# A change to a kernel

A Trainium2 kernel in raw Bass. Each change is traced through the code before it is run; then its result is given, and at the end why.

## The inputs

From the reference program:

~~~python
D_MODEL = 2048
BATCH = 1
SEQ = 256
DEPTH = 2
F32 = jnp.float32
ALPHA = (2.0 * DEPTH) ** 0.25
BETA = (8.0 * DEPTH) ** -0.25
RWKV_HEAD_DIM = 64
RWKV_DIM = D_MODEL // 2
RWKV_HEADS = RWKV_DIM // RWKV_HEAD_DIM
DECAY_LORA = 96
ICL_LORA = 96
GATE_LORA = 256
W_DECAY_SCALE = 0.606531
RWKV_GN_EPS = 64e-5
RWKV_SHIFT_COLS = 3 * RWKV_DIM + DECAY_LORA + ICL_LORA + GATE_LORA
GLA_HEADS = 4
GLA_VDIM = D_MODEL // 2
GLA_KDIM = GLA_VDIM // 2
GLA_DK = GLA_KDIM // GLA_HEADS
GLA_DV = GLA_VDIM // GLA_HEADS
GLA_GATE_LORA = 16
GLA_GATE_NORMALIZER = 16.0
GLA_CHUNK = 64
AB_IN = RWKV_SHIFT_COLS + 2 * GLA_KDIM + GLA_VDIM + GLA_GATE_LORA + GLA_VDIM
AB_OUT = RWKV_DIM + GLA_VDIM
DIFF_HEAD_DIM = 64
DIFF_V_DIM = 2 * DIFF_HEAD_DIM
DIFF_HEADS = D_MODEL // DIFF_V_DIM
DIFF_Q_DIM = DIFF_HEADS * 2 * DIFF_HEAD_DIM
DIFF_VDIM_TOT = DIFF_HEADS * DIFF_V_DIM
Q_BLOCK = 128
ROPE_THETA = 10000.0
D_FF = -(-(8 * D_MODEL) // (3 * 256)) * 256
N_EVEN = (DEPTH + 1) // 2
~~~

The reference program's inputs, by name, type and shape:

~~~text
x: float32 [1, 256, 2048]
c: float32 [1, 2048]
ada_w: float32 [2, 2, 2048, 6144]
ada_b: float32 [2, 2, 6144]
ln_g: float32 [2, 2, 2048]
ln_b: float32 [2, 2, 2048]
ffn_w_in: float32 [2, 2048, 11264]
ffn_w_out: float32 [2, 5632, 2048]
ab_w_in: float32 [1, 2048, 6608]
ab_w_out: float32 [1, 2048, 2048]
rwkv_mu: float32 [1, 3520]
rwkv_w0: float32 [1, 2, 1024]
rwkv_w_up: float32 [1, 2, 96, 1024]
rwkv_a0: float32 [1, 1024]
rwkv_a_up: float32 [1, 96, 1024]
rwkv_g_up: float32 [1, 256, 1024]
rwkv_k_k: float32 [1, 1024]
rwkv_k_a: float32 [1, 1024]
rwkv_r_k: float32 [1, 16, 64]
rwkv_gn_g: float32 [1, 1024]
rwkv_gn_b: float32 [1, 1024]
gla_gate_up: float32 [1, 2, 16, 512]
gla_gate_b: float32 [1, 2, 512]
gla_norm_g: float32 [1, 256]
diff_w_in: float32 [1, 2048, 6144]
diff_w_out: float32 [1, 2048, 2048]
diff_lambda: float32 [1, 4, 64]
diff_subln_g: float32 [1, 128]
~~~

## The kernel

This version passes the check below. Parts that the changes do not touch are left out, as marked.

~~~python
from contextlib import ExitStack
import numpy as np
import concourse.bass as bass
from concourse import mybir
ALU = mybir.AluOpType
ACT = mybir.ActivationFunctionType
F32 = mybir.dt.float32
F32R = mybir.dt.float32r
AX_X = mybir.AxisListType.X
P = 128
D = 2048
SEQ = 256
NT = SEQ // P
KT = D // P
W = 512
UK = 4
# ... lines 17 to 29 left out
DV = 256
# ... lines 31 to 36 left out
ABC = -(-Z // W)
# ... lines 38 to 45 left out
EPS = 1e-5
# ... lines 47 to 88 left out
def build_trunk(nc, x_in, c_in, ada_w, ada_b, ln_g, ln_b, ffn_w_in, ffn_w_out, ab_w_in, ab_w_out,
# ... lines 90 to 92 left out
    with ExitStack() as ctx:
        def sb(name, shape, dt=F32, stack=ctx):
            return stack.enter_context(nc.sbuf_tensor("s_" + name, shape, dt))
        def sem(name):
            return ctx.enter_context(nc.semaphore(name))
# ... lines 98 to 104 left out
        small = sb("small", [P, 96])
        folded = sb("folded", [P, 64])
        raw = sb("raw", [P, 4, UK, W])
# ... lines 108 to 130 left out
        wh = sb("wh", [P, 2, UK, W], F32R, stack=r2)
        wl = sb("wl", [P, 2, UK, W], F32R, stack=r2)
        hth = sb("hth", [P, KT, SEQ], F32R, stack=r2)
        htl = sb("htl", [P, KT, SEQ], F32R, stack=r2)
        htmp = sb("htmp", [P, 2, 2, SEQ], stack=r2)
# ... lines 136 to 212 left out
        pb = ctx.enter_context(nc.psum_tensor("pb", [P, 2, W], F32))
        py = ctx.enter_context(nc.psum_tensor("py", [P, 2, W], F32))
        pt = ctx.enter_context(nc.psum_tensor("pt", [P, 2, W], F32))
# ... lines 216 to 237 left out
        C_FFN0, C_DIFF, C_OUT1, C_FFN1 = 17, 17 + 33, 17 + 33 + 12, 17 + 33 + 16
# ... lines 239 to 266 left out
        hi_done = sem("hi_done")
        lo_done = sem("lo_done")
# ... lines 269 to 275 left out
        h_scaled = sem("h_scaled")
        h_hi = sem("h_hi")
        h_lo = sem("h_lo")
# ... lines 279 to 345 left out
        g_var = sem("g_var")
        g_rstd = sem("g_rstd")
        g_on = sem("g_on")
        g_oT = sem("g_oT")
        split_hi = sem("split_hi")
        split_lo = sem("split_lo")
# ... lines 352 to 357 stand in the diff
        x_scaled = sem("x_scaled")
        out_ready = sem("out_ready")
        pb_done = sem("pb_done")
        pb_free = sem("pb_free")
        py_done = sem("py_done")
        py_free = sem("py_free")
        gu_turned = sem("gu_turned")
        guh_ready = sem("guh_ready")
# ... lines 366 to 399 left out
        backs = ada_w.rearrange("a b (k p) (c n) -> (a b) k p c n", p=P, c=3)[:, :, :, 0:2, D // 2:D]
        parts = ada_w.rearrange("a b (k p) (c n) -> (a b) c k p n", p=P, c=3)
        def load_unit(sp, c, s, src, width=W, first=False):
            if not first:
                sp.wait_ge(lo_done, c * 4 + s + 1)
            sp.dma_start(raw[:, s, :, 0:width], src).then_inc(raw_in[s], 16)
        def load_part(sp, u, slot, src, split=False):
# ... lines 407 to 409 left out
            sp.dma_start(to, src).then_inc(wide_in[slot], 16)
        def high(act, c, s, width=W):
            act.wait_ge(raw_in[s], c * 16 + (16 * len(JOBS) + 16))
            act.wait_ge(unit_done, c * 4 + s + 1)
            act.activation(wh[:, s % 2, :, 0:width], raw[:, s, :, 0:width], ACT.Copy).then_inc(hi_done, 1)
        def low(dve, c, s, width=W):
# ... lines 416 to 421 stand in the diff
            sp.dma_start(raw[:, s], src).then_inc(raw_in[s], 16)
        def cond_unit(dve, j, s):
            for k in range(UK * s, UK * s + UK):
                i = k % UK
                if i == 0:
                    dve.wait_ge(raw_in[s], j * 16 + 16)
                if k < 2:
                    dve.wait_ge(ada_step, j * 17 + 1)
                    dve.tensor_scalar(acc[:, k % 2], raw[:, s, i], silu_c[:, k:k + 1], None,
                                      ALU.mult).then_inc(ada_step, 1)
                else:
                    dve.wait_ge(ada_step, j * 17 + k)
                    dve.scalar_tensor_tensor(acc[:, k % 2], raw[:, s, i], silu_c[:, k:k + 1],
                                             acc[:, k % 2], ALU.mult, ALU.add).then_inc(ada_step, 1)
        def cond_sum(dve, j, first=False):
            dve.wait_ge(ada_step, j * 17 + 17)
            if not first:
                dve.wait_ge(ada_cols, j)
            dve.tensor_tensor(asum[:], acc[:, 0], acc[:, 1], ALU.add).then_inc(ada_step, 1)
        def part_step(dve, u, half, slot, k, taken=None, frm=None):
            frm = adaw[:, slot] if frm is None else frm
            dve.wait_ge(wide_in[slot], half * 16 + 144)
            if isinstance(k, int) and k == 0:
                if taken is not None:
# ... lines 446 to 455 left out
        def part_cols(pe, g, bank=None):
            pe.wait_ge(ada_step, g * 16 + (PART_STEPS + 16))
            pe.wait_ge(ada_out, g + FIRST_JOBS)
            bank = pt[:, 1] if bank is None else bank
# ... lines 460 to 469 left out
        def diff_fold_turn(dve, half):
            dve.wait_ge(ada_step, 8 * 16 + (PART_STEPS + 16))
            dve.transpose(qkv[:, half, 5 * D // 2:3 * D], wide[:, half * D // 2:(half + 1) * D // 2])
        def diff_fold_sum(dve):
            dve.drain()
            for half in range(2):
                ins = dve.tensor_reduce(folded[:, 32 * half:32 * half + 32],
                                        qkv[:, half, 5 * D // 2:3 * D].rearrange("p (b i) -> p b i", i=32), AX_X, ALU.add)
            ins.then_inc(fold_ready, 1)
        def fold_cols(pe, g, n, bank=None):
            bank = pt[:, 1] if bank is None else bank
# ... lines 481 to 483 left out
        def fold_store(dve, g, bank=None):
            bank = pt[:, 1] if bank is None else bank
            dve.wait_ge(ada_cols, g + (FIRST_JOBS + 1))
            for b in range(4):
                r = slice(32 * b, 32 * b + 32)
                ins = dve.tensor_tensor(ada_flat[r, bass.ds(g * 16 + 32, 16)], bank[r, b:64:4],
                                        tab[r, bass.ds(g * 16 + (T_ADA + 32), 16)], ALU.add)
            ins.then_inc(ada_out, 1)
        def part_store(dve, g, bank=None):
            bank = pt[:, 1] if bank is None else bank
# ... lines 494 to 502 left out
        def cond_cols(pe, j, first=False, bank=None):
            pe.wait_ge(ada_step, j * 17 + 18)
            if not first:
                pe.wait_ge(ada_out, j)
            bank = pt[:, 1] if bank is None else bank
            for m in range(4):
                mm = pe.matmul(bank[:, m:m + 1], asum[:, m * P:(m + 1) * P], ones[:, 0:1], start=(m == 0),
                               stop=True, skip_group_check=True)
            mm.then_inc(ada_cols, 1)
        def cond_store(dve, j, bank=None):
            bank = pt[:, 1] if bank is None else bank
            at = JOBS[j] * 4
            dve.wait_ge(ada_cols, j + 1)
# ... lines 516 to 528 stand in the diff
                    o = bank[:, i, 0:width]
                    pe.matmul(o, a_hi, w_hi, start=start and k == 0, stop=False)
                    pe.matmul(o, a_hi, w_lo, start=False, stop=False)
# ... lines 532 to 580 stand in the diff
                act.activation(hth[:, k - 1], htmp[:, g % 2, 0], ACT.Copy).then_inc(h_hi, 1)
                if g == 3:
                    high(act, c, 2)
            if len(groups) == 8:
                high(act, c, 3)
        def factors_dve(dve, sub):
            dve.tensor_scalar(small[:, 0:16], ada[:, sub, 16:32], 1.0, None, ALU.add)
            dve.drain()
            if sub:
                g, b = T_LN_G + 16 * (sub - 1), T_LN_B + 16 * (sub - 1)
                dve.tensor_tensor(small[:, 16:32], small[:, 0:16], tab[:, b:b + 16], ALU.mult)
                dve.drain()
                dve.tensor_tensor(small[:, 16:32], small[:, 16:32], ada[:, sub, 0:16], ALU.add)
                dve.tensor_tensor(small[:, 0:16], small[:, 0:16], tab[:, g:g + 16], ALU.mult)
                dve.drain()
        def first_factors(dve, half):
            cols = slice(half * KT // 2, (half + 1) * KT // 2)
            dve.drain()
            dve.tensor_scalar(small[:, cols], ada[:, 0, KT + half * KT // 2:KT + (half + 1) * KT // 2], 1.0, None, ALU.add)
# ... lines 600 to 609 stand in the diff
                ins.then_inc(x_ready, 1)
            def scaled(g):
                k = 2 * g
# ... lines 613 to 619 stand in the diff
                dve.tensor_tensor(htl[:, 2 * g:2 * g + 2, :], htmp[:, g % 2],
                                  hth[:, 2 * g:2 * g + 2, :].bitcast(F32), ALU.subtract).then_inc(h_lo, 1)
            def two_groups(g):
                scaled(g)
                scaled(g + 1)
                lower(g)
                lower(g + 1)
            if part == 1:
                two_groups(4)
                return
            if part == 2:
                two_groups(6)
# ... lines 632 to 642 stand in the diff
            two_groups(4)
            low(dve, c, 2)
            two_groups(6)
            low(dve, c, 3)
        def split_act(act, call):
            for g in range(KT // 2):
                act.activation(hth[:, 2 * g:2 * g + 2], xf[:, 2 * g:2 * g + 2], ACT.Copy).then_inc(split_hi, 1)
        def split_dve(dve, call):
            for g in range(KT // 2):
                dve.wait_ge(split_hi, call * 8 + g + 1)
                dve.tensor_tensor(htl[:, 2 * g:2 * g + 2], xf[:, 2 * g:2 * g + 2],
                                  hth[:, 2 * g:2 * g + 2].bitcast(F32), ALU.subtract).then_inc(split_lo, 1)
        def gate_pe(pe, n, g, bank, late=False):
# ... lines 656 to 661 left out
            for m in range(4):
                k = 32 + 4 * g + m
                mm = pe.matmul(bank[:, m * P:(m + 1) * P], ada[:, n, k:k + 1].to_broadcast((P, P)), ident,
# ... lines 665 to 669 left out
        late_gates = (pt[:, 1], pb[:, 1], pa[:, 0], pa[:, 1])
# ... lines 671 to 675 left out
        stats = small[:, 40:88].rearrange("p (i c s) -> p i c s", i=NT, s=6)
        def end_block(dve, n, q):
            cols = slice(q * W, (q + 1) * W)
# ... lines 679 to 683 left out
            for i in range(NT):
                dve.tensor_tensor(ysum[:, i, cols], ysum[:, i, cols], gate_bc[:, cols], ALU.mult)
            dve.drain()
            for i in range(NT):
                dve.scalar_tensor_tensor(xt[:, i, cols], xt[:, i, cols], ALPHA, ysum[:, i, cols], ALU.mult, ALU.add)
            dve.drain()
            for i in range(NT):
                dve.bn_stats(stats[:, i, q], xt[:, i, cols])
        def end_last(dve, i, bank, free, scale):
            cols = slice(3 * W, 4 * W)
            dve.tensor_tensor(ysum[:, i, cols], bank, gate_bc[:, cols], ALU.mult).then_inc(free, 1)
            dve.drain()
            dve.scalar_tensor_tensor(xt[:, i, cols], xt[:, i, cols], scale, ysum[:, i, cols], ALU.mult, ALU.add)
            dve.drain()
            dve.bn_stats(stats[:, i, 3], xt[:, i, cols])
        def end_dve(dve, n):
            dve.drain()
            for i in range(NT):
                dve.bn_aggr(small[:, 88 + 2 * i:90 + 2 * i], stats[:, i].rearrange("p c s -> p (c s)"))
            dve.drain()
            for i in range(NT):
                ins = dve.tensor_scalar(small[:, 34 + i:35 + i], small[:, 89 + 2 * i:90 + 2 * i], EPS, None, ALU.add)
            ins.then_inc(end_var, 1)
            if n == 0:
                part_store(dve, 2)
# ... lines 709 to 718 stand in the diff
            pool.sem_inc(passed, 1)
            quarters = [(i, slice(q * W, (q + 1) * W)) for q in range(4) for i in range(NT)]
            for i, cols in quarters:
                pool.tensor_tensor(xt[:, i, cols], xt[:, i, cols], lng[:, cols], ALU.mult)
            pool.drain()
            for i, cols in quarters:
                pool.tensor_tensor(xt[:, i, cols], xt[:, i, cols], lnb[:, cols], ALU.add)
            pool.drain().then_inc(x_scaled, 1)
        def out_sp(sp, c0, wv, first=0):
            for q in range(first, 4):
                for s in range(4):
                    load_unit(sp, c0 + q, s, wv[s, :, :, q * W:(q + 1) * W])
        def out_act(act, c0, n0, n, ahead=0):
            end_load(act, n)
            for q in range(4):
                for s in range(4):
# ... lines 735 to 742 left out
                    if 0 <= g < 4:
                        gate_act(act, n, g, pb[:, g % 2])
        def out_dve(dve, c0, n0, n, ahead=0):
            for q in range(4):
                for s in range(4):
                    if q or s >= ahead:
                        low(dve, c0 + q, s)
# ... lines 750 to 758 left out
        def out_pe(pe, c0, n0, n, ready=None, last=None):
            def between(q, s):
                if last is not None and q == 0 and s == 0:
                    last()
                if last is not None and q == 0 and s == 2:
                    pe.wait_ge(head_done, GH)
                if 0 <= 4 * q + s - 1 < 4:
                    gate_pe(pe, n, 4 * q + s - 1, pb[:, (s - 1) % 2])
            for q in range(4):
                project(pe, c0 + q, n0 + q, (hth, htl), pa_done, pa_free, pa, ready=None if q else ready,
                        between=lambda s, q=q: between(q, s))
        def rotate(pool, b, half):
            x = qkv[:, :, b * W + half * 2 * P:b * W + (half + 1) * 2 * P].rearrange("p i (n c f) -> p i n c f", c=2, f=32)
            x1, x2 = x[:, :, :, 0], x[:, :, :, 1]
            t1, t2 = A_tmp[:, 0], A_tmp[:, 1]
            def wave(at):
                return cst[:, at:at + 32 * NT].rearrange("p (i f) -> p i f", f=32).unsqueeze(2).to_broadcast((P, NT, 4, 32))
# ... lines 776 to 781 left out
            pool.tensor_tensor(x1, x1, t2, ALU.subtract)
            pool.tensor_tensor(x2, x2, t1, ALU.add)
            pool.drain().then_inc(at_rot, 1)
        def at_pair_bank(m):
            return pb[:, m % 2]
        def ffn_sp(sp, c0, layer, u0, groups):
# ... lines 788 to 795 left out
            def step(g):
                for n in range(8):
                    load_unit(sp, g * 3 + (c0 - 1) + n // 4, n % 4, w_in[n // 4, bass.ds(g, 1), n % 4])
                    if g <= 2 * groups and n:
                        part(g, n - 1)
                for q in range(4):
                    load_unit(sp, g * 3 + (c0 + 1), q, w_out[bass.ds(g - 1, 1), q])
                    if g <= 2 * groups and g % 2 and q in (1, 2):
# ... lines 804 to 808 left out
        def ffn_act(act, c0, f, n_pa, n):
            def gate_up(c, g, first=False):
                for s in range(4 if first else 1, 4):
# ... lines 812 to 822 left out
            def turned(g):
                act.wait_ge(gu_turned, g + 1)
                act.activation(guh[:, 0:2].rearrange("p k t -> p (k t)"), pt[:, 0], ACT.Copy)
                act.activation(guh[:, 2:4].rearrange("p k t -> p (k t)"), pb[:, 0], ACT.Copy).then_inc(guh_ready, 1)
# ... lines 827 to 842 left out
        def ffn_dve(dve, c0, f, u0, n_end, p0):
            def product(i, c, g):
# ... lines 845 to 850 left out
                dve.tensor_tensor(gu[:, i], gu[:, i], pb[:, i], ALU.mult).then_inc(pb_free, 1)
            def add(c, q, u):
                for i in range(NT):
# ... lines 854 to 858 left out
                    dve.tensor_tensor(y, y, py[:, i], ALU.add).then_inc(py_free, 1)
            def lower(g):
# ... lines 861 to 863 left out
                dve.tensor_tensor(gul[:, 2:4].rearrange("p k t -> p (k t)"), pb[:, 0],
                                  guh[:, 2:4].rearrange("p k t -> p (k t)").bitcast(F32), ALU.subtract).then_inc(gul_ready, 1)
# ... lines 866 to 911 left out
            cols = slice(3 * W, 4 * W)
# ... lines 913 to 965 left out
        def block_of(q):
            half, n = divmod(q, 2 * ABC)
# ... lines 968 to 990 left out
        def _(sp):
            sp.dma_start(cst[:], consts).then_inc(const_in, 16)
            sp.wait_ge(rows_zero, 1)
            for col, src in vectors():
                tile = max(i for i in range(4) if TABS[i] <= col)
                r = col - TABS[tile]
                sp.dma_start(rows[r:r + src.shape[0], tile, 0:src.shape[1]], src).then_inc(rows_in, 16)
# ... lines 998 to 1002 left out
            for q in range(4 * ABC):
# ... lines 1004 to 1006 left out
                load_unit(sp, q // 4, q % 4, ab_w[s, :, :, c * W:c * W + width_of(c)], width_of(c), first=q < 4)
# ... lines 1008 to 1022 left out
            out_sp(sp, 13, ab_wo, first=1)
            ffn_sp(sp, C_FFN0, 0, 48, 5)
            dw = diff_w_in[0].rearrange("(s i p) n -> s p i n", p=P, i=UK)
            for u in range(48):
                j, g = BLOCKS[u // 4]
                load_unit(sp, u // 4 + C_DIFF, u % 4, dw[u % 4, :, :, j * D + g * W:j * D + (g + 1) * W])
# ... lines 1029 to 1037 left out
            ffn_sp(sp, C_FFN1, 1, 144, 1)
            out_v = out[0].rearrange("(i p) d -> p i d", p=P)
            for half in range(2):
                for i in range(NT):
                    sp.wait_ge(out_ready, 2 * half + i + 1)
                    cols = slice(half * D // 2, (half + 1) * D // 2)
                    sp.dma_start(out_v[:, i, cols], xt[:, i, cols]).then_inc(out_sem, 16)
            sp.wait_ge(out_sem, 64)
        @block.gpsimd
        def _(pool):
# ... lines 1048 to 1052 left out
            pool.memset(small[:, 95:96], -0.5)
            pool.drain().then_inc(bd_zero, 1)
            half_neg = small[:, 95:96]
            for c in range(PAIRS):
# ... lines 1057 to 1059 left out
                pool.tensor_tensor(small[:, 24:28], small[:, 16:20], half_neg.to_broadcast((P, NCH)),
                                   ALU.pow).then_inc(ys_rstd, 1)
            def gla_norm(h):
                pool.wait_ge(g_sq, h + 1)
                if h:
                    pool.wait_ge(g_on, h)
                pool.tensor_scalar(small[:, 28:30], small[:, 28:30], 1.0 / DV, EPS, ALU.mult, ALU.add)
                pool.drain()
# ... lines 1068 to 1077 stand in the diff
                pool.wait_ge(at_sq, m + 1)
                pool.tensor_scalar(s[:, :, 22:24], s[:, :, 20:22], 1.0 / P, EPS, ALU.mult, ALU.add)
                pool.drain()
                pool.tensor_tensor(s[:, :, 22:24], s[:, :, 22:24], half_neg.unsqueeze(1).to_broadcast((P, 2, NT)), ALU.pow)
                pool.drain()
                pool.tensor_tensor(s[:, :, 18:20], s[:, :, 22:24], s[:, :, 12:14], ALU.mult).then_inc(at_rstd, 1)
            def turned_block(b, between=None):
                pool.wait_ge(pa_free, 2 + 2 * (17 + FG + b + 1))
                pool.sem_inc(passed, 1)
                rotate(pool, b, 0)
                if between is not None:
                    norm(between)
                rotate(pool, b, 1)
            for b in TURNED[0:4]:
                turned_block(b)
            norm(0)
            turned_block(5, between=1)
            turned_block(6)
            norm(2)
            turned_block(8, between=3)
# ... lines 1098 to 1104 stand in the diff
        @block.scalar
        def _(act):
            act.wait_ge(tab_turned, 1)
            act.activation(tab[:], pa[:, 0, 0:T_N], ACT.Copy).then_inc(tab_copied, 1)
            act.wait_ge(tab_copied, 1)
            act.activation(silu_c[:], tab[:, T_C:T_C + KT], ACT.Silu).then_inc(silu_ready, 1)
            high(act, 0, 0)
            high(act, 0, 1)
            turn_act(act, 0, 0, range(0, 4))
            def rounded(q):
                high(act, q // 4, q % 4, width_of(block_of(q)[0]))
            for c in range(ABC):
                cols = slice(c * W, c * W + width_of(c))
# ... lines 1118 to 1120 left out
                act.activation(z[:, 0, cols], pa[:, 0, 0:width_of(c)], ACT.Copy).then_inc(front_free, 1)
                act.wait_ge(unit_done, 2 * c + 4)
                act.activation(z[:, 1, cols], pa[:, 1, 0:width_of(c)], ACT.Copy).then_inc(front_free, 1)
# ... lines 1124 to 1130 left out
            act.activation(R_pad[0:LORA, 0:2, 1:1 + SEQ], py[0:LORA, 0].rearrange("p (j t) -> p j t", t=SEQ), ACT.Copy)
            act.activation(R_pad[:, 2:4, 1:1 + SEQ], py[:, 1].rearrange("p (j t) -> p j t", t=SEQ),
# ... lines 1133 to 1150 left out
            def z_own(m):
                for j in range(3):
                    src = P1[:, j * SEQ:(j + 1) * SEQ] if j < 2 else P2[:, 0:SEQ]
                    ins = act.activation(R_zo[:, j], src, ACT.Identity, scale=omu[:, m + 8 * j:m + 8 * j + 1])
                ins.then_inc(zf_ready, 1)
            def decays(m):
# ... lines 1157 to 1159 left out
                for j in range(2):
                    ins = act.activation(R_lw[:, j], P3[:, j * SEQ:(j + 1) * SEQ], ACT.Sigmoid,
                                         bias=tab[:, T_W0 + 8 * j + m:T_W0 + 8 * j + m + 1])
                ins.then_inc(up_act, 1)
# ... lines 1164 to 1256 left out
            def gla_head(h):
                act.wait_ge(g_oT, h + 1)
                for j in range(2):
                    ins = act.activation(xf[:, 8 + 2 * h + j], G_turn[:, j * SEQ:(j + 1) * SEQ], ACT.Identity,
                                         scale=tab[:, T_NG + j:T_NG + j + 1])
                ins.then_inc(head_done, 1)
# ... lines 1263 to 1387 left out
            act.dma_start(xt[:], x_in[0].rearrange("(i p) d -> p i d", p=P)).then_inc(x_in_sem, 16)
            out_act(act, 13, 13, 0, ahead=2)
            high(act, C_FFN0, 0)
            high(act, C_FFN0, 1)
            turn_act(act, 1, C_FFN0)
            ffn_act(act, C_FFN0, 0, 17, 1)
# ... lines 1394 to 1400 stand in the diff
                    act.wait_ge(pa_done, 17 + FG + b + 1)
                    if b == 2:
                        act.wait_ge(x_scaled, 2)
                else:
                    act.wait_ge(unit_done, 4 * C_DIFF + 4 * b + 6)
                act.activation(qkv[:, i, b * W:(b + 1) * W], pa[:, i], ACT.Copy).then_inc(pa_free, 1)
            def out_evicted(q, i):
# ... lines 1408 to 1412 left out
                act.activation(ysum[:, i, q * W:(q + 1) * W], (py if q == 1 else pa)[:, i], ACT.Copy).then_inc(pa_free, 1)
            def turned_qk(h):
# ... lines 1415 to 1417 left out
                act.activation(A_qkT[:, h % 2].rearrange("p j t -> p (j t)"), pt[:, 0], ACT.Copy).then_inc(at_T, 1)
            def exps(h):
# ... lines 1420 to 1422 left out
                for c in range(2):
                    for i in range(NT):
                        m = 2 * c + i
                        act.activation(A_e[:, h % 2, c, i], py[:, c, i * SEQ:(i + 1) * SEQ], ACT.Exp,
                                       scale=0.125, bias=A_s[:, h, 4 + m:5 + m], accum_out=A_s[:, h, 8 + m:9 + m])
                act.drain().then_inc(at_exp, 1)
            def turned_p(m):
# ... lines 1430 to 1432 left out
                act.activation(A_pT[:, 0].rearrange("p k t -> p (k t)"), pt[:, 1], ACT.Copy)
# ... lines 1434 to 1443 left out
            def high_group(g):
                act.wait_ge(at_scaled, 2 * g + 2)
                b = BLOCKS.index((1, g))
                src = qkv[:, :, b * W:(b + 1) * W].rearrange("p i (j t) -> p j i t", t=P)
                act.activation(hth[:, 4 * g:4 * g + 4].rearrange("p j (i t) -> p j i t", t=P), src, ACT.Copy).then_inc(at_hi, 1)
            def high_pair(m):
                act.wait_ge(at_oT, m + 1)
                act.activation(hth[:, 2 * m:2 * m + 2].rearrange("p j t -> p (j t)"), at_pair_bank(m), ACT.Copy,
                               scale=small[:, 75:76]).then_inc(at_hi, 1)
            for w in range(3, UNITS + 16):
# ... lines 1454 to 1459 left out
                if o < 15:
                    high(act, C_DIFF + (w + 1) // 4 if o < -1 else C_OUT1 + (o + 1) // 4, (w + 1) % 4)
# ... lines 1462 to 1478 left out
                if 0 <= w - OUT_GATE - 1 < 4:
                    gate_act(act, 2, w - OUT_GATE - 1, pb[:, (w - OUT_GATE - 1) % 2])
# ... lines 1481 to 1484 left out
            high(act, C_FFN1, 0)
            high(act, C_FFN1, 1)
            turn_act(act, 3, C_FFN1)
            ffn_act(act, C_FFN1, FG, n_of[FG], 3)
        @block.vector
        def _(dve):
            dve.sem_inc(lo_done, 4)
            dve.sem_inc(ada_step, 1)
# ... lines 1493 to 1509 left out
            def back_sum(c, i):
                bank, cols = back_bank(c)[:, i, 0:width_of(c)], slice(c * W, c * W + width_of(c))
# ... lines 1512 to 1516 left out
                dve.tensor_tensor(z[:, i, cols], z[:, i, cols], bank, ALU.add).then_inc(back_free, 1)
# ... lines 1518 to 1541 left out
            for j in range(4):
                n = LORA if j < 2 else P
                ins = dve.scalar_tensor_tensor(R_lora[0:n, j], pad4[0:n, j, 1:1 + SEQ], omu[0:n, 24 + j:25 + j],
                                               R_lora[0:n, j], ALU.mult, ALU.add)
            ins.then_inc(lora_mixed, 1)
# ... lines 1547 to 1551 left out
            def mix(n):
# ... lines 1553 to 1556 left out
                for j in (1, 0, 2):
                    o = R_rk[:, j] if j < 2 else R_v[:, n % 2]
                    ins = dve.scalar_tensor_tensor(o, R_sh[:, j], hmu[:, n + 8 * j:n + 8 * j + 1], R_zo[:, j], ALU.mult, ALU.add)
                ins.then_inc(rkv_mixed, 1)
# ... lines 1561 to 1607 left out
            def first(n):
# ... lines 1609 to 1614 left out
                dve.tensor_tensor(R_W[:], R_C0[:], eye2.unsqueeze(1).to_broadcast((P, NU, CH)), ALU.add).then_inc(first_ready, 1)
# ... lines 1616 to 1631 left out
            def moments(c):
# ... lines 1633 to 1639 left out
                dve.tensor_scalar(small[:, 16:20], R_mv[:, :, 1], GN_EPS, None, ALU.add).then_inc(ys_var, 1)
            def normed(c):
                dve.wait_ge(ys_rstd, c + 1)
                for k in range(NCH):
                    ins = dve.tensor_scalar(R_yn[:, k], R_y[:, k], R_mv[:, k, 0:1], small[:, 24 + k:25 + k],
                                            ALU.subtract, ALU.mult)
                ins.then_inc(ybd_ready, 1)
# ... lines 1647 to 1653 left out
            def logits(h):
                dve.wait_ge(g_gate, h + 1)
                for d in range(2):
                    ins = dve.tensor_scalar(L_x[:, h, d], G_gate[h][:, d * SEQ:(d + 1) * SEQ],
                                            tab[:, T_GB + d * GH + h:T_GB + d * GH + h + 1], None, ALU.add)
                ins.then_inc(g_logit, 1)
                dve.drain()
                ins = dve.scalar_tensor_tensor(L_b[:, h], L_x[:, h], -1.0, L_x[:, h], ALU.mult, ALU.max)
                dve.drain()
                if h % 2:
                    ins.then_inc(g_x, 1)
                    x = L_x[:, h - 1:h + 1]
                    dve.tensor_scalar(x, x, 0.0, 1.0 / 16, ALU.min, ALU.mult)
            def logs(pair):
# ... lines 1668 to 1672 left out
                for h in range(2):
                    dve.tensor_tensor_scan(b[:, h, 0], reset, x[:, h, 0], 0.0, ALU.mult, ALU.add)
                    ins = dve.tensor_tensor_scan(b[:, h, 1][:, ::-1], reset, x[:, h, 1][:, ::-1], 0.0, ALU.mult, ALU.add)
                ins.then_inc(g_logs, 1)
# ... lines 1677 to 1688 left out
            def attended(h):
                dve.wait_ge(g_att, h + 1)
                for d in range(2):
                    mask = cst[:, C_GLA + d * P:C_GLA + (d + 1) * P].unsqueeze(1).to_broadcast((P, NT, P))
                    ins = dve.scalar_tensor_tensor(L_att[:, h % 2, d],
                                                   G_att[:, d * SEQ:(d + 1) * SEQ].rearrange("p (i n) -> p i n", n=P), 3e38,
                                                   mask, ALU.min, ALU.mult)
                ins.then_inc(g_attm, 1)
# ... lines 1697 to 1712 left out
            def gated(h):
# ... lines 1714 to 1716 left out
                for i in range(NT):
                    at = Z_OG + h * DV
                    ins = dve.scalar_tensor_tensor(L_o[:, h % 2, i], G_out[h % 2][:, i * DV:(i + 1) * DV], small[:, 32 + i:33 + i],
                                                   z[:, i, at:at + DV], ALU.mult, ALU.mult)
                ins.then_inc(g_on, 1)
            def split_low(g):
                dve.wait_ge(split_hi, g + 1)
                dve.tensor_tensor(htl[:, 2 * g:2 * g + 2], xf[:, 2 * g:2 * g + 2],
                                  hth[:, 2 * g:2 * g + 2].bitcast(F32), ALU.subtract).then_inc(split_lo, 1)
# ... lines 1726 to 1845 left out
            def maxima(h):
                dve.wait_ge(at_scores, h + 1)
                for c in range(2):
                    dve.tensor_reduce(A_s[:, h, 2 * c:2 * c + 2], py[:, c].rearrange("p (i k) -> p i k", k=SEQ), AX_X, ALU.max)
                dve.drain()
                dve.tensor_scalar(A_s[:, h, 4:8], A_s[:, h, 0:4], -0.125, None, ALU.mult).then_inc(at_bias, 1)
            def weights(h):
# ... lines 1853 to 1855 left out
                dve.scalar_tensor_tensor(A_s[:, h, 16:18], A_s[:, h, 14:16], small[:, 74:75], A_s[:, h, 8:10],
# ... lines 1857 to 1859 left out
                for i in range(NT):
# ... lines 1861 to 1863 left out
                    ins = dve.scalar_tensor_tensor(p, e(1), A_s[:, h, 16 + i:17 + i], e(0), ALU.mult, ALU.add)
                ins.then_inc(at_p, 1)
            def normed(m):
                dve.wait_ge(at_rstd, m + 1)
                for n in range(2):
                    h = 2 * m + n
                    for i in range(NT):
                        at = (n * NT + i) * P
                        ins = dve.tensor_scalar(qkv[:, i, head_cols(0, h)], at_pair_bank(m)[:, at:at + P],
                                                A_s[:, h, 18 + i:19 + i], None, ALU.mult)
                ins.then_inc(at_on, 1)
            def scaled(m):
                dve.wait_ge(at_oT, m + 1)
                to = qkv[:, :, pair_cols(1, m)].rearrange("p i (j t) -> p j i t", t=P)
                dve.tensor_scalar(to, at_pair_bank(m).rearrange("p (j i t) -> p j i t", j=2, t=P), small[:, 75:76], None,
                                  ALU.mult).then_inc(at_scaled, 1)
            def low_group(g):
                dve.wait_ge(at_hi, g + 1)
                b = BLOCKS.index((1, g))
                src = qkv[:, :, b * W:(b + 1) * W].rearrange("p i (j t) -> p j i t", t=P)
                dve.tensor_tensor(htl[:, 4 * g:4 * g + 4].rearrange("p j (i t) -> p j i t", t=P), src,
                                  hth[:, 4 * g:4 * g + 4].bitcast(F32).rearrange("p j (i t) -> p j i t", t=P),
                                  ALU.subtract).then_inc(at_done, 2)
            def low_pair(m):
                dve.wait_ge(at_hi, m - 1)
                dve.scalar_tensor_tensor(htl[:, 2 * m:2 * m + 2].rearrange("p j t -> p (j t)"), at_pair_bank(m), small[:, 75:76],
                                         hth[:, 2 * m:2 * m + 2].bitcast(F32).rearrange("p j t -> p (j t)"),
                                         ALU.mult, ALU.subtract).then_inc(at_done, 1)
            for w in range(3, UNITS + 16):
# ... lines 1893 to 1905 left out
                if o < 15:
                    low(dve, C_DIFF + (w + 1) // 4 if o < -1 else C_OUT1 + (o + 1) // 4, (w + 1) % 4)
# ... lines 1908 to 1917 left out
                if w == 43:
                    fold_store(dve, 8, pb[:, 1])
# ... lines 1920 to 1932 left out
            turn_dve(dve, 3, C_FFN1)
            ffn_dve(dve, C_FFN1, FG, 44, 3, 144)
            end_dve(dve, 3)
            dve.wait_ge(ln_in, 4 * 32)
            def centred(i, half):
                x, cols = xt[:, i, half * D // 2:(half + 1) * D // 2], slice(half * D // 2, (half + 1) * D // 2)
                dve.scalar_tensor_tensor(x, x, small[:, 88 + 2 * i:89 + 2 * i], lng[:, cols], ALU.subtract, ALU.mult)
            def finished(i, half):
                x, cols = xt[:, i, half * D // 2:(half + 1) * D // 2], slice(half * D // 2, (half + 1) * D // 2)
                dve.scalar_tensor_tensor(x, x, small[:, 38 + i:39 + i], lnb[:, cols], ALU.mult, ALU.add).then_inc(out_ready, 1)
            centred(0, 0)
            centred(1, 0)
            dve.drain()
            dve.wait_ge(end_rstd, 4)
            finished(0, 0)
            centred(0, 1)
            finished(1, 0)
            centred(1, 1)
            dve.drain()
            finished(0, 1)
            finished(1, 1)
        @block.tensor
        def _(pe):
            pe.sem_inc(unit_done, 2)
            pe.sem_inc(pa_free, 2)
# ... lines 1958 to 1963 left out
            cond_cols(pe, 0, first=True)
# ... lines 1965 to 1967 left out
            turn_pe(pe, 0, range(0, 4))
            for q in range(4 * ABC):
# ... lines 1970 to 1972 left out
                if q < 2:
                    pe.wait_ge(h_lo, 2 * q + 2)
                if q == 2 * ABC:
                    pe.wait_ge(h_lo, 8)
                free = None
                if q % 2 == 0 and back:
                    free = (front_free, ABC - 1) if c == 1 else (back_free, c - 2) if c else None
                elif q % 2 == 0 and c:
                    free = (front_free, c - 1)
                multiply(pe, q // 4, q % 4, (hth, htl), bank, width_of(c), start=q % 2 == 0, stop=q % 2 == 1,
                         tile0=in_done if q % 2 else None, k0=UK * s, free=free)
                if q in (17, 33, 49):
                    part_cols(pe, q // 16 - 2)
                if q in (19, 21):
                    turn_pe(pe, 0, range(q - 15, q - 13))
            pe.wait_ge(back_free, 2 * ABC)
            pe.sem_inc(pa_done, ABC)
            pe.sem_inc(pa_free, 2 * ABC)
            for j, (a, b) in enumerate(((Z_WD, Z_AD), (Z_AD, Z_GD), (Z_GD, Z_GD + P), (Z_GD + P, Z_Q))):
                for i in range(NT):
                    at = (j % 2) * SEQ + i * P
                    mm = pe.transpose(py[0:b - a, j // 2, at:at + P], z[:, i, a:b], ident)
            mm.then_inc(lora_turned, 1)
            pe.wait_ge(lora_ready, 3)
            def two(out_, lhs, rhs, start=False):
                for r in (slice(0, CH), slice(CH, P)):
                    mm = pe.matmul(out_[r], lhs[r], rhs[r], start=start, stop=True, skip_group_check=True)
                return mm
            def unit(bank, u, width=CH):
                return bank[:, u * width:(u + 1) * width]
# ... lines 2003 to 2086 left out
            def first(n):
# ... lines 2088 to 2388 left out
            pe.sem_inc(pb_free, 2)
            pe.sem_inc(py_free, 2)
# ... lines 2391 to 2442 left out
            def slot(u):
# ... lines 2444 to 2455 left out
                if u == 7:
                    pe.wait_ge(lam_prod, 2)
                    pe.matmul(pb[:, 1, 0:1], ones[0:1, :], A_lam[0:1, 261:262], start=True, stop=True).then_inc(lam_mm, 1)
# ... lines 2459 to 2462 left out
            for b in range(1, len(BLOCKS)):
                project(pe, b + C_DIFF, b + (17 + FG), (hth, htl), pa_done, pa_free, pa,
                        between=lambda s, b=b: slot(4 * b + s))
# ... lines 2466 to 2494 left out
~~~

## The check

Each version is built for the chip and then run in the instruction-level simulator with its race detector on. The run must end, and the outputs must be finite and agree with the reference within bounds. A version can fail by a data race, a semaphore race, a deadlock, NaN or inf, wrong values, a read of memory that it has not written, or a refusal by the build. The simulator fills memory that was never written with NaN and refuses most reads of bytes that still belong to an earlier tile.

## Change 1, to the kernel above

~~~diff
--- before.py
+++ after.py
@@ -352,6 +352,7 @@
         ln_in = sem("ln_in")
         gate_mm = sem("gate_mm")
         gate_out = sem("gate_out")
+        lo_first = sem("lo_first")
         end_var = sem("end_var")
         end_rstd = sem("end_rstd")
         x_ready = sem("x_ready")
@@ -416,6 +417,10 @@
             dve.wait_ge(hi_done, c * 4 + s + 1)
             dve.tensor_tensor(wl[:, s % 2, :, 0:width], raw[:, s, :, 0:width],
                               wh[:, s % 2, :, 0:width].bitcast(F32), ALU.subtract).then_inc(lo_done, 1)
+        def low_first(pool, c, half):
+            k = slice(2 * half, 2 * half + 2)
+            pool.wait_ge(hi_done, c * 4 + 1)
+            pool.tensor_tensor(wl[:, 0, k], raw[:, 0, k], wh[:, 0, k].bitcast(F32), ALU.subtract).then_inc(lo_first, 1)
         def load_first(sp, j, s, src):
             if not (isinstance(j, int) and j == 0):
                 sp.wait_ge(ada_step, j * 17 + (4 * s - 12))
@@ -516,13 +521,18 @@
             dve.tensor_tensor(ada_flat[:, at:at + 4], bank[:, 0:4], tab[:, T_ADA + at:T_ADA + at + 4],
                               ALU.add).then_inc(ada_out, 1)
         def multiply(pe, c, s, lhs, bank, width=W, start=True, stop=True, tile0=None, k0=None,
-                     free=None):
-            pe.wait_ge(lo_done, c * 4 + s + 5)
+                     free=None, groups=None, mid=None, first=None):
+            if first is None:
+                pe.wait_ge(lo_done, c * 4 + s + 5)
             hi, lo = lhs
             for i in range(NT):
                 if free is not None:
                     pe.wait_ge(free[0], free[1] * 2 + 1 + i)
                 for k in range(UK):
+                    if first is not None and i == 0 and k % 2 == 0:
+                        pe.wait_ge(lo_first, first - 1 + k // 2)
+                    if groups is not None and i == 0 and k % 2 == 0:
+                        pe.wait_ge(h_lo, groups + k // 2 + 1)
                     kk = (k0 if k0 is not None else UK * s) + k
                     a_hi, a_lo = hi[:, kk, i * P:(i + 1) * P], lo[:, kk, i * P:(i + 1) * P]
                     w_hi, w_lo = wh[:, s % 2, k, 0:width], wl[:, s % 2, k, 0:width]
@@ -532,49 +542,52 @@
                     mm = pe.matmul(o, a_lo, w_hi, start=False, stop=stop and k == UK - 1)
                 if i == 0 and tile0 is not None:
                     mm.then_inc(tile0, 1)
+                if i == 0 and mid is not None:
+                    mid()
             mm.then_inc(unit_done, 1)
-        def project(pe, c, n, lhs, done, free, bank, width=W, call=None, between=None, ready=None):
+        def project(pe, c, n, lhs, done, free, bank, width=W, call=None, between=None, ready=None, mid=None):
             for s in range(4):
-                if call is not None:
-                    pe.wait_ge(h_lo, 8 * call + 2 * s + 2)
                 if ready is not None:
                     pe.wait_ge(ready, 2 * s + 2)
                 multiply(pe, c, s, lhs, bank, width, start=(s == 0), stop=(s == 3), tile0=done if s == 3 else None,
-                         free=(free, n) if s == 0 else None)
+                         free=(free, n) if s == 0 else None, groups=None if call is None else 8 * call + 2 * s, first=None if s or not call else 2 * call,
+                         mid=None if mid is None else lambda s=s: mid(s))
                 if between is not None:
                     between(s)
-        def turn_bank(g):
-            return (py, pb)[g % 2]
+        def turn_bank(call, g):
+            return (py, pb, pt)[g % 3] if call else (py, pb)[g % 2]
         def back_bank(c):
             return (pb, pa)[c % 2]
         def turn_pe(pe, call, groups):
             for g in groups:
                 n = call * 8 + g
-                if n >= 2:
-                    pe.wait_ge(h_scaled, n - 1)
-                    pe.wait_ge(h_hi, n - 1)
-                if call and g % 4 == 0:
-                    pe.wait_ge(x_ready, 2 * call - 1 + g // 4)
+                deep = 3 if call else 2
+                if g >= deep:
+                    pe.wait_ge(h_scaled, n + 1 - deep)
+                    pe.wait_ge(h_hi, n + 1 - deep)
+                if call and g % 2 == 0:
+                    pe.wait_ge(x_ready, 4 * (call - 1) + g // 2 + 1)
                 for j in range(2):
                     for i in range(NT):
-                        mm = pe.transpose(turn_bank(g)[:, j, i * P:(i + 1) * P],
+                        mm = pe.transpose(turn_bank(call, g)[:, j, i * P:(i + 1) * P],
                                           xt[:, i, (2 * g + j) * P:(2 * g + j + 1) * P], ident)
                 mm.then_inc(tr_done, 1)
         def turn_project(pe, call, c, n):
-            turn_pe(pe, call, range(0, 4))
+            turn_pe(pe, call, range(0, 3))
             project(pe, c, n, (hth, htl), pa_done, pa_free, pa, call=call,
-                    between=lambda s: turn_pe(pe, call, range(4 + 2 * s, 6 + 2 * s)) if s < 2 else None)
+                    between=lambda s: turn_pe(pe, call, range(4 + 2 * s, 6 + 2 * s)) if s < 2 else None,
+                    mid=lambda s: turn_pe(pe, call, range(3, 4)) if s == 0 else None)
         def turn_act(act, call, c, groups=range(0, 8)):
             shift = small[:, 16:32] if call else ada[:, 0, 0:16]
             for g in groups:
                 n = call * 8 + g
                 k = 2 * g + 1
-                if g == groups[0]:
+                if call == 0 and g == groups[0]:
                     act.wait_ge(h_scaled, n + 1)
                 act.wait_ge(tr_done, n + 1)
                 if g >= 2:
                     act.wait_ge(h_lo, n - 1)
-                src = turn_bank(g)[:, 1, 0:SEQ]
+                src = turn_bank(call, g)[:, 1, 0:SEQ]
                 act.activation(htmp[:, g % 2, 1], src, ACT.Identity, scale=small[:, k:k + 1], bias=shift[:, k:k + 1])
                 act.activation(hth[:, k], src, ACT.Identity, scale=small[:, k:k + 1], bias=shift[:, k:k + 1])
                 act.wait_ge(h_scaled, n + 1)
@@ -600,10 +613,10 @@
             dve.drain()
         def turn_dve(dve, call, c, part=None):
             shift = small[:, 16:32] if call else ada[:, 0, 0:16]
-            def normal(half):
-                if half == 0:
+            def normal(q):
+                if q == 0:
                     dve.wait_ge(end_rstd, call)
-                cols = slice(half * D // 2, (half + 1) * D // 2)
+                cols = slice(q * W, (q + 1) * W)
                 for i in range(NT):
                     ins = dve.tensor_scalar(xt[:, i, cols], xt[:, i, cols], small[:, 88 + 2 * i:89 + 2 * i],
                                             small[:, 38 + i:39 + i], ALU.subtract, ALU.mult)
@@ -613,7 +626,7 @@
                 dve.wait_ge(tr_done, call * 8 + g + 1)
                 if g >= 2:
                     dve.wait_ge(h_lo, call * 8 + g - 1)
-                dve.tensor_scalar(htmp[:, g % 2, 0], turn_bank(g)[:, 0, 0:SEQ], small[:, k:k + 1], shift[:, k:k + 1],
+                dve.tensor_scalar(htmp[:, g % 2, 0], turn_bank(call, g)[:, 0, 0:SEQ], small[:, k:k + 1], shift[:, k:k + 1],
                                   ALU.mult, ALU.add).then_inc(h_scaled, 1)
             def lower(g):
                 dve.wait_ge(h_hi, call * 8 + g + 1)
@@ -632,11 +645,16 @@
                 return
             if call:
                 normal(0)
+                normal(1)
             two_groups(0)
-            low(dve, c, 0)
+            if not call:
+                low(dve, c, 0)
             two_groups(2)
             if call:
-                normal(1)
+                normal(2)
+                normal(3)
+                dve.wait_ge(lo_first, 2 * call)
+                dve.sem_inc(lo_done, 1)
             low(dve, c, 1)
             if part == 0:
                 return
@@ -709,10 +727,14 @@
                 dve.drain()
             if n < 3:
                 factors_dve(dve, n + 1)
-        def end_norm(pool, n):
+        def end_norm(pool, n, c=None):
+            if c is not None:
+                low_first(pool, c, 0)
             pool.wait_ge(end_var, n + 1)
             pool.tensor_tensor(small[:, 38:40], small[:, 34:36], small[:, 95:96].to_broadcast((P, NT)),
                                ALU.pow).then_inc(end_rstd, 1)
+            if c is not None:
+                low_first(pool, c, 1)
         def end_pool(pool, n):
             pool.wait_ge(ln_in, n * 32 + 32)
             pool.wait_ge(h_lo, 8 * n + 16)
@@ -1068,10 +1090,10 @@
                 pool.tensor_tensor(small[:, 32:34], small[:, 28:30], half_neg.to_broadcast((P, NT)), ALU.pow).then_inc(g_rstd, 1)
             for h in range(GH):
                 gla_norm(h)
-            end_norm(pool, 0)
+            end_norm(pool, 0, C_FFN0)
             end_pool(pool, 0)
             pool.memset(ysum[:], 0.0).then_inc(ysum_zero, 1)
-            end_norm(pool, 1)
+            end_norm(pool, 1, C_DIFF)
             end_pool(pool, 1)
             def norm(m):
                 s = A_s[:, 2 * m:2 * m + 2]
@@ -1098,7 +1120,7 @@
             turned_block(9)
             for m in range(4, DH // 2):
                 norm(m)
-            end_norm(pool, 2)
+            end_norm(pool, 2, C_FFN1)
             end_pool(pool, 2)
             pool.memset(ysum[:], 0.0).then_inc(ysum_zero, 1)
             end_norm(pool, 3)
@@ -1394,7 +1416,7 @@
             high(act, C_DIFF, 0)
             high(act, C_DIFF, 1)
             turn_act(act, 2, C_DIFF)
-            act.wait_ge(x_ready, 4)
+            act.wait_ge(x_ready, 8)
             act.dma_start(A_lam[0:1, 0:256], diff_lambda.rearrange("a b n -> a (b n)")).then_inc(lam_in, 16)
             def evicted(b, i):
                 if i == 0:
~~~

### Trace

1. Hunks in order.
- `lo_first`: one new semaphore.
- `low_first`: GpSimd computes half of `wl[:, 0]` from `raw[:, 0]` and `wh[:, 0]`.
- `multiply`: new `groups`, `mid` and `first`; waits move inside the k loop.
- `project`: passes these on; the `h_lo` wait moves.
- `turn_bank(call, g)`: rotates py, pb, pt when call > 0.
- `turn_pe`: depth 3, `x_ready` per two groups. `turn_project`: group 3 moves into `mid`.
- `turn_act`: the first `h_scaled` wait stays only for call 0.
- `turn_dve`: four `normal` quarters; `low(dve, c, 0)` replaced by a `lo_first` wait and a `sem_inc` on `lo_done`.
- `end_norm`: takes c; three of its four calls pass one. ACT's `x_ready` wait goes from 4 to 8.

2. Operands of `low_first`. `k = slice(2*half, 2*half+2)` gives [P, 2, 512] on each operand: `raw[:, 0, k]`, `wh[:, 0, k].bitcast(F32)` and output `wl[:, 0, k]`. All are SBUF, so the Trainium skill's ban on GpSimd touching PSUM (PSUM page) is not met. The two halves cover k = 0..3, which is all of UK. Unit s = 0 lives in raw slot 0 and wh/wl slot 0.

3. Is wl slot 0 free when GpSimd writes it? The pool waits `hi_done, c*4+1`, set by `high(act, c, 0)`, which waits `unit_done, c*4+1`. `unit_done` starts at 2, so 4c-1 units are done, the last being 4c-2, the previous user of slot 0. The same chain covers the DMA into raw, through `raw_in[0]`. That closes the write.

4. Counts on `lo_first`. Calls 1, 2 and 3 produce 1,2 / 3,4 / 5,6. In `multiply`, `first = 2*call`, so k=0 waits 2·call-1 and k=2 waits 2·call: for call 2, 3 and 4. `i == 1` rereads what `i == 0` already waited for. With `call=None` or s>0, `first` is None and the `lo_done` wait stays. Only one engine increments, with a full instruction between the two increments.

5. `lo_done` bookkeeping. Unit 4c used to raise it to 4c+5. Now DVE waits `lo_first, 2 * call` and does `sem_inc(lo_done, 1)`. Could a sequencer increment overtake an earlier pending `low`? The preceding one is unit 4c-1, consumed by PE before the block end, and `end_dve` drains after it. `low(dve, c, 1)` follows the `sem_inc`. Each unit still contributes one. SP's reload of raw slot 0 waits `(c+1)*4+1 = 4c+5`, which now implies that both pool halves are read and, through `hi_done`, that ACT has read it.

6. `x_ready`. `normal(q)` increments once per quarter of 512 columns, so four per call. `turn_pe` waits 4(call-1)+g//2+1: for call 1, g=0→1, 2→2, 4→3, 6→4. Group g uses columns 256g to 256g+255, and two groups fill one quarter. Group 3, issued alone, is covered by group 2's wait earlier on PE. After call 2 the total is 8, matching ACT's new wait. Writes to `xt` by `end_pool` still wait `h_lo, 8 * n + 16`, all eight groups.

7. `h_lo` in `multiply`. Unit s uses tiles 4s..4s+3, which are groups 2s and 2s+1. The waits are 8·call+2s+1 at k=0 and +2 at k=2. For call 1, s=3: 15 and 16, the last being group 7. Correct.

8. Bank reuse at depth 3. Groups 0..7 take py, pb, pt, py, pb, pt, py, pb. Group g waits n+1-3 = n-2 on `h_scaled` and `h_hi`, which is group g-3, the last user of that bank. ACT's two reads of half 1 precede its `h_hi` for that group, so the wait covers them too. DVE reads `[:, 0]` and ACT `[:, 1]`, different banks.

9. Is pt free at group 2 of a call, which carries no such wait? Group 2 waits `x_ready`, incremented by DVE after `end_dve`. In call 1, `part_store(dve, 2)` reads pt[:, 1] on DVE ahead of that, and `factors_dve` drains. After ffn 0, DVE's own reads of pt and pb lie earlier in its program, and ACT's copies signal `guh_ready`, which DVE's `lower` evidently follows. In call 3, ACT's `pt[:, 0]` and `pt[:, 1]` copies feed PE through the attention semaphores. Some wait lines here are left out. After the call, the fourth unit waits for all `h_lo`, so both pt banks are read before PE can go on.

10. The dropped `h_scaled` wait in `turn_act`. Did it order `small[:, 0:32]`? `factors_dve` writes these and ends in a drain, then `x_ready` goes to PE, then `tr_done` to ACT. `htmp` and `hth` from the previous call follow the same path, since PE's earlier reads of `hth` precede the transposes. Call 0, whose factors need the wait, keeps it.

11. Deadlock, by hand for call 1. The pool's first `low_first` needs `high(act, 17, 0)`, issued before `turn_act`, hence with no need of `end_rstd` on printed lines. Pow follows, then half 1. DVE: `normal(0)`, `normal(1)`, groups 0 and 1. PE: transposes 0–2, then unit 0 with i=0, then group 3 through `mid`. That needs only `lo_first` 1 and 2, `h_lo` 9 and 10, and pa free, so DVE's `scaled(3)` gets its input. DVE then lowers 2 and 3, normalises quarters 2 and 3, and increments `lo_done`. PE finishes unit 0 and issues 4 and 5 on `x_ready` 3. ACT's `high(act, c, 2)` after g=3 needs unit 0 done, already reachable. Group 7 needs group 4 in ACT, which follows that `high`. No cycle appears.

12. `mid` inside a unit. Between i=0 and i=1 of `pa`, transposes write py only; `pa` accumulation bits lie in other banks, and by the PSUM page `first_mm` clears only its own bank.

13. Calls 2 and 3 repeat step 11 with C_DIFF = 50 and C_FFN1 = 100: `high(act, C_DIFF, 0)` comes after `ffn_act`, and `high(act, C_FFN1, 0)` after the attention loop, both before `turn_act`. `end_norm(pool, 3)` passes no c, so no stray increment arises.

14. Weighing. No fault was found. The riskiest new access is the transpose of group 2 into both pt banks with no wait on their last readers; `pe.wait_ge(x_ready, 4 * (call - 1) + g // 2 + 1)` closes it as far as the printed lines go. The remaining doubt is the omitted ffn and attention lines. The forecast is a pass.

Verdict before the run: it passes the check (chance of passing: 83 in 100).

### Result

The version passed the check. It also gave the right result on a Trainium2 chip.

## Why change 1 passed

A near version failed with a semaphore race:

~~~text
SemaphoreRace: Pool (I-1311) increments semaphore 112:lo_done from 72 to 73 and is not ordered after SP (I-374)'s wait for it >= 72, which can be met by DVE (I-5204) (incremented it to 72) and also by this update: on hardware the wait may pass after either.
~~~

From that version to this one (the hunks that bear on the fault; 6 others are left out):

~~~diff
--- before.py
+++ after.py
@@ -353,4 +353,7 @@
         gate_mm = sem("gate_mm")
         gate_out = sem("gate_out")
+        lo_first = sem("lo_first")
+        end_var = sem("end_var")
+        end_rstd = sem("end_rstd")
         x_ready = sem("x_ready")
         x_scaled = sem("x_scaled")
@@ -415,9 +418,8 @@
             dve.tensor_tensor(wl[:, s % 2, :, 0:width], raw[:, s, :, 0:width],
                               wh[:, s % 2, :, 0:width].bitcast(F32), ALU.subtract).then_inc(lo_done, 1)
-        def low_first(pool, c):
+        def low_first(pool, c, half):
+            k = slice(2 * half, 2 * half + 2)
             pool.wait_ge(hi_done, c * 4 + 1)
-            pool.tensor_tensor(wl[:, 0, 0:2], raw[:, 0, 0:2], wh[:, 0, 0:2].bitcast(F32), ALU.subtract)
-            pool.tensor_tensor(wl[:, 0, 2:4], raw[:, 0, 2:4], wh[:, 0, 2:4].bitcast(F32), ALU.subtract)
-            pool.drain().then_inc(lo_done, 1)
+            pool.tensor_tensor(wl[:, 0, k], raw[:, 0, k], wh[:, 0, k].bitcast(F32), ALU.subtract).then_inc(lo_first, 1)
         def load_first(sp, j, s, src):
             if not (isinstance(j, int) and j == 0):
@@ -520,6 +522,7 @@
                               ALU.add).then_inc(ada_out, 1)
         def multiply(pe, c, s, lhs, bank, width=W, start=True, stop=True, tile0=None, k0=None,
-                     free=None, groups=None, mid=None):
-            pe.wait_ge(lo_done, c * 4 + s + 5)
+                     free=None, groups=None, mid=None, first=None):
+            if first is None:
+                pe.wait_ge(lo_done, c * 4 + s + 5)
             hi, lo = lhs
             for i in range(NT):
@@ -527,4 +530,6 @@
                     pe.wait_ge(free[0], free[1] * 2 + 1 + i)
                 for k in range(UK):
+                    if first is not None and i == 0 and k % 2 == 0:
+                        pe.wait_ge(lo_first, first - 1 + k // 2)
                     if groups is not None and i == 0 and k % 2 == 0:
                         pe.wait_ge(h_lo, groups + k // 2 + 1)
@@ -546,5 +551,5 @@
                     pe.wait_ge(ready, 2 * s + 2)
                 multiply(pe, c, s, lhs, bank, width, start=(s == 0), stop=(s == 3), tile0=done if s == 3 else None,
-                         free=(free, n) if s == 0 else None, groups=None if call is None else 8 * call + 2 * s,
+                         free=(free, n) if s == 0 else None, groups=None if call is None else 8 * call + 2 * s, first=None if s or not call else 2 * call,
                          mid=None if mid is None else lambda s=s: mid(s))
                 if between is not None:
@@ -647,5 +654,6 @@
                 normal(2)
                 normal(3)
-                dve.wait_ge(lo_done, c * 4 + 5)
+                dve.wait_ge(lo_first, 2 * call)
+                dve.sem_inc(lo_done, 1)
             low(dve, c, 1)
             if part == 0:
~~~

The weak point is `lo_done`, on which SP waits by count before reloading raw slots. It can stand for "these units are lowered, in order" only while each increment that a wait did not count is ordered after that wait or after the increments that the wait counted.

In the near version Pool's `low_first` ended in `pool.drain().then_inc(lo_done, 1)`. For c = 17 that is the update from 72 to 73. SP's wait for 72 is `c * 4 + s + 1` with c = 17, s = 3: it guards `raw[:, 3]` until unit 67 is lowered. Pool waited only for `hi_done` 69, which orders it neither after SP's wait nor after DVE's increment for unit 67. Either update could supply 72, so the slot could be overwritten before DVE had read it. The message names this Pool update, the SP wait and the DVE update.

In this version `low_first` increments `lo_first`. PE's first unit waits on that, and DVE runs `dve.wait_ge(lo_first, 2 * call)` then `dve.sem_inc(lo_done, 1)`. DVE thus supplies this count itself, after unit 67's `low` and the drains in `end_dve` and before `low(dve, c, 1)`. The total is still 4c+5 after unit 4c. The deciding rule is the message's: an increment that a wait did not count, and by which the wait could also be met, must be ordered after that wait or after the increments that the wait counted.

The trace in hindsight. Steps 4 and 5 came nearest: step 4 recounts `lo_first` on one engine, and step 5 recounts `lo_done` to 4c+5 and asks whether `sem_inc` could overtake a `low`. Neither asks what a Pool increment of `lo_done` would do, which is the risk the near run shows.

Step 13 is false at "C_FFN1 = 100": 17+33+16 is 66. Nothing else in the trace depends on it.

Step 14 ranks the `pt` reuse as riskiest; the `lo_done` count was at least as exposed. Step 9 rests partly on left-out ffn and attention lines ("evidently follows"). The pass settles that doubt for the check, and the chip run gave the right result.

To carry over. When one unit of a counted sequence moves to another engine, check every wait on the shared semaphore for a count that either engine could supply first. Here a separate semaphore, with the original engine adding the count after waiting on it, kept the order.
